# A change to a kernel

A Trainium2 kernel in raw Bass. Each change is traced through the code before it is run; then its result is given, and at the end why.

## The inputs

From the reference program:

~~~python
D_MODEL = 1024
BATCH = 1
SEQ = 512
DEPTH = 2
GRID_W = 64
CTX_LEN = 256
N_MOD = 9
D_FF = 2816
MACARON = 0.5
A_HEADS = 8
QK_NOPE = 64
QK_ROPE = 32
V_DIM = 64
Q_RANK = 384
KV_RANK = 256
A_WIDTH = A_HEADS * V_DIM
ATTN_SCALE = 1.0 / math.sqrt(QK_NOPE + QK_ROPE)
ROPE_BASE = 10000.0
Q_BLOCK = 128
CHUNK = 128
B_GROUPS = 4
B_GROUP_CH = 128
B_WIDTH = B_GROUPS * B_GROUP_CH
OFF_KV = Q_RANK
OFF_KR = Q_RANK + KV_RANK
OFF_B = OFF_KR + QK_ROPE
IN_E = OFF_B + 2 * B_WIDTH
CONV_W = 31
LN_EPS = 1e-5
RMS_EPS = 1e-6
ALPHA = (2 * DEPTH) ** 0.25
BETA = (8 * DEPTH) ** -0.25
N_EVEN = (DEPTH + 1) // 2
N_ODD = DEPTH // 2
_first_inputs = first_inputs
_narrow_inputs = first_inputs
DEPTH_2 = 1
GLA_HEADS = 4
GLA_DK = 128
GLA_DV = 128
GLA_RANK = 16
GLA_TAU = 16.0
GLA_CHUNK = 16
DIL_PATTERNS = ((128, 1), (512, 4), (2048, 16))
DIL_GROUPS = 3
DIL_HEADS = 4
DIL_DH = 128
DIL_BLOCK = 128
N_GROUPS = 4
EXPERTS_PER_GROUP = 8
N_EXPERTS = N_GROUPS * EXPERTS_PER_GROUP
TOP_K = 2
def setup_inputs(seed=0):
    out = dict(first_inputs(seed))
    for name, value in second_inputs(seed + 1).items():
        if name != "x":
            out[name + "_2"] = value
    return out
def setup_inputs(seed=0):
    import zlib
    import numpy as np
    out = dict(_drawn_inputs(seed))
    spreads = {}
    factors = {'gla_out_norm_g_2': 3.579,
     'dil_q_norm_g_2': 8.0,
     'dil_k_norm_g_2': 8.0,
     'b_branch_gate_2': 8.0,
     'b_router_group_2': 6.793,
     'b_router_expert_2': 6.36,
     'norm2_g_2': 2.827}
    for name, (base, spread) in spreads.items():
        noise = np.random.default_rng([zlib.crc32(name.encode()), seed]).standard_normal(out[name].shape)
        drawn = base * np.exp(spread * noise) if base else spread * noise
        out[name] = jnp.asarray(drawn.astype(out[name].dtype))
    for name, factor in factors.items():
        out[name] = (out[name] * factor).astype(out[name].dtype)
    return out
~~~

## The kernel

This version passes the check below. Parts that the changes do not touch are left out, as marked.

~~~python
import math
from contextlib import ExitStack
import concourse.bass as bass
from concourse import mybir
P = 128
ACT = mybir.ActivationFunctionType
ALU = mybir.AluOpType
AXX = mybir.AxisListType.X
F32 = mybir.dt.float32
F32R = mybir.dt.float32r
U32 = mybir.dt.uint32
I32 = mybir.dt.int32
D = 1024
KD = D // P
S = 512
# ... lines 16 to 25 left out
HEADS = 8
# ... lines 27 to 38 left out
EXPERTS = 32
# ... lines 40 to 42 left out
SLOTS = 4
# ... lines 44 to 86 left out
class WeightRing:
# ... lines 88 to 90 left out
        self.used = {}
    def plan(self, bodies, tail, source, per=SLOTS):
        self.sections.append((self.total, per, bodies, tail, source))
        self.total += per * bodies + tail
    def _load(self, sp, n, i, r):
        base, per, _, _, source = self.sections[n]
# ... lines 97 to 100 left out
        elif base + per * i + r >= SLOTS:
            before = base + per * i + r - SLOTS
# ... lines 103 to 110 left out
        for n, (base, per, bodies, tail, _) in enumerate(self.sections):
# ... lines 112 to 129 left out
    def ahead(self, sp, *used):
# ... lines 131 to 133 left out
        base, per, bodies, tail, _ = self.sections[self.entered - 1]
# ... lines 135 to 170 left out
def plan_weights(k):
# ... lines 172 to 227 left out
    def merge(view, i, r):
# ... lines 229 to 247 left out
def load_and_modulate(k, chosen, gate_rows):
    nc, a, W = k.nc, k.a, k.weights
    NT = T0 // P
    with ExitStack() as st:
# ... lines 252 to 275 left out
        def _(sp):
            for name in FIRST:
                sp.dma_start(vec[COLUMN[name]:COLUMN[name] + KD, 0, :], k.flat[name]).then_inc(s_first, 16)
            sp.dma_start(k.ident[:], a["k_ident"]).then_inc(s_con, 16)
# ... lines 280 to 283 left out
        def _(pool):
            pool.memset(k.ones[:], 1.0).then_inc(s_clear, 1)
# ... lines 286 to 301 left out
        def _(pe):
# ... lines 303 to 324 left out
            pe.transpose(half(6)[:, 512 - 2 * KD:512], vec[0:2 * KD, 0, :], k.ident[0:2 * KD, 0:2 * KD]).then_inc(s_vt, 1)
# ... lines 326 to 378 left out
        def _(dve):
# ... lines 380 to 410 left out
            dve.wait_ge(s_vc, 2)
# ... lines 412 to 417 stand in the diff
        for at, width in halves:
# ... lines 419 to 421 left out
def ffn_stage(k, name, l, s, idx, segments, extra=None, norm=None, gate=None):
    nc, W = k.nc, k.weights
    T = sum(n for _, _, n in segments)
# ... lines 425 to 428 left out
    with ExitStack() as st:
# ... lines 430 to 447 left out
        G, U, Y = k.PS[0:2], k.PS[2:4], k.PS[0:2]
        CREDIT = 2
        @block.sync
        def _(sp):
            def used(first, n):
# ... lines 453 to 466 left out
        def _(pe):
# ... lines 468 to 513 left out
            def columns(i, n, steps):
                before = sum(extras_of(n, extra)[:steps[0]])
                for q in range(before, before + sum(extras_of(n, extra)[c] for c in steps)):
                    pe.wait_ge(s_acc, i * (A * KD * conds) + (q + 1) * KD * conds)
                    for half in range(2):
                        j = i * (2 * A) + (2 * (extra.first + q) + half)
                        for w in range(conds):
                            out = cols[:, j:j + 1, w] if isinstance(j, int) else cols[:, bass.ds(j, 1), w]
                            ins = pe.matmul(out, acc[:, q % slots, w, half * P:(half + 1) * P], k.ones[:, 0:1], start=True, stop=True)
                    ins.then_inc(s_col, 1)
            if gate:
                chosen, rows = gate
# ... lines 526 to 531 stand in the diff
        @block.scalar
        def _(act):
# ... lines 534 to 537 left out
            def group(i, n, last=False):
                for c in range(n + 4):
                    if c < n:
                        for b in range(2):
                            f = 2 * (c // 2) + b
                            if c % 2 == 0:
# ... lines 544 to 546 left out
                                act.activation(tmp[:, b, :], G[b][:, 0:T], ACT.Silu).then_inc(s_silu, 1)
# ... lines 548 to 569 left out
        def _(dve):
# ... lines 571 to 576 left out
            def group(i, n, last=False):
                for c in range(n + 4):
                    for b in range(2):
# ... lines 580 to 589 left out
                        elif c % 2:
                            dve.wait_ge(s_silu, i * FG + (f + 1))
                            dve.wait_ge(s_tile, i * (2 * CH) + (2 * c + b + 1))
                            dve.tensor_tensor(tmp[:, b, :], tmp[:, b, :], U[b][:, 0:T], ALU.mult).then_inc(s_mul, 1)
                            dve.wait_ge(s_fhi, i * FG + (f + 1))
                            dve.tensor_tensor(f_lo[:, f, :], tmp[:, b, :], f_hi[:, f, :].bitcast(F32), ALU.subtract).then_inc(s_flo, 1)
                    before = sum(extras_of(n, extra)[:c])
# ... lines 597 to 661 left out
class Boundary:
    def __init__(self, k, st, name, ledger, columns, bufs, operand, keeps=True, **changed):
# ... lines 664 to 668 left out
        self.base = dict(ledger.done)
# ... lines 670 to 675 stand in the diff
    def wait(self, eng, what, n, u):
# ... lines 677 to 679 left out
    def wait_added(self, eng, n, u):
        self.wait(eng, "added", n, u)
    def wait_columns(self, eng):
        eng.wait_ge(self.ledger.cols, self.nth)
    def bank(self, u, m):
        r = 4 * u + m % 3
        return self.k.PS[r // 2][:, 512 * (r % 2):512 * (r % 2) + HALF]
# ... lines 687 to 690 left out
        return self.source[:, kk, HALF * u:HALF * u + HALF]
# ... lines 692 to 700 stand in the diff
        self.wait(act, "centred", kk + 1, u)
# ... lines 702 to 720 left out
    def dve_centre(self, dve, u, kk):
        if kk == 0:
            self.wait(dve, "mean", 1, u)
# ... lines 724 to 730 left out
    def dve_rs(self, dve, u):
        self.wait(dve, "var", 1, u)
# ... lines 733 to 791 left out
class Activated(Boundary):
# ... lines 793 to 795 left out
    def wait_added(self, eng, n, u):
        eng.wait_ge(self.finished, n)
# ... lines 798 to 806 left out
    def act_square(self, act, u, kk):
        self.wait(act, "centred", kk + 1, u)
        if u and kk == 0:
            self.wait(act, "var", 1, 0)
        self.inc(act.activation(self.sq[:, kk, :], self.x(u, kk), ACT.Square), "squared", u)
    def dve_rs(self, dve, u):
        self.wait(dve, "var", 1, u)
# ... lines 814 to 829 left out
        self.inc(dve.tensor_tensor(self.h_lo[:, kk, at], self.z[:, kk % 4, :], self.h_hi[:, kk, at].bitcast(F32), ALU.subtract), "lo", u)
class Twice(Boundary):
# ... lines 832 to 841 left out
    def act_square(self, act, u, kk):
        if u and kk == 0:
            self.wait(act, "var", 2, 0)
# ... lines 845 to 856 left out
    def dve_rs_again(self, dve, u):
        self.wait(dve, "var", 2, u)
# ... lines 859 to 881 left out
class Opening:
    def region(self, w, c):
        return w[:, SLOT * (c % 2):SLOT * (c % 2) + SLOT]
    def pe_head(self, pe, nb, during):
        k = self.k
        for u in range(2):
            for c in range(2):
                hi, lo = (wide(self.region(w, c)) for w in (self.w_hi, self.w_lo))
# ... lines 890 to 895 stand in the diff
                        bank = k.PS[2 * c + b][:, 512 * u:512 * u + HALF]
# ... lines 897 to 901 left out
class Ffn(Opening):
# ... lines 903 to 916 left out
        self.loads = 2 + FGS * self.per + len(group_loads(FREST, extra))
# ... lines 918 to 929 left out
    def sync(self, sp):
        def used(first, n):
# ... lines 932 to 938 left out
    def pe_columns(self, pe, i, n, steps):
        before = sum(extras_of(n, self.extra)[:steps[0]])
# ... lines 941 to 956 left out
    def pe_chunk(self, pe, i, n, c, x_ready=None):
        k = self.k
        G, U, Y = k.PS[0:2], k.PS[2:4], k.PS[0:2]
        pe.wait_ge(self.s_lo, i * CH + (c + 1))
        rows = KD if c < n else n
        hi, lo = (wide(self.region(w, c), 256, rows) for w in (self.w_hi, self.w_lo))
        x_hi, x_lo = (self.h_hi, self.h_lo) if c < n else (self.f_hi, self.f_lo)
        bank = (Y if c >= n else U if c % 2 else G)
# ... lines 965 to 1026 left out
    def act_gate(self, act, i, c, halves=False):
        k = self.k
        for b in range(2):
            f = 2 * (c // 2) + b
            tmp = self.tmp[:, b, :]
            if c % 2 == 0:
# ... lines 1033 to 1035 left out
                G = by_bank(k.PS[b]) if halves else k.PS[b][:, 0:S]
                act.activation(split_halves(tmp) if halves else tmp, G, ACT.Silu).then_inc(self.s_silu, 1)
# ... lines 1038 to 1040 left out
    def act_group(self, act, i, n, last=False, first=False, tail=False):
# ... lines 1042 to 1069 left out
    def dve_gate(self, dve, i, c, halves=False):
        k = self.k
        for b in range(2):
# ... lines 1073 to 1076 left out
            cut, U = (split_halves(tmp), by_bank(k.PS[2 + b])) if halves else (tmp, k.PS[2 + b][:, 0:S])
# ... lines 1078 to 1089 left out
    def dve_modulation(self, dve, i, n, c):
        before = sum(extras_of(n, self.extra)[:c])
# ... lines 1092 to 1105 left out
    def dve_group(self, dve, i, n, last=False, first=False, tail=False, between=lambda c: None):
# ... lines 1107 to 1134 left out
class Projection:
# ... lines 1136 to 1140 left out
        self.loads = 4
    PIECES = 2
# ... lines 1143 to 1150 left out
    def bank(self, nb, u, x):
        return self.k.PS[0][:, 512 * x + HALF * u:512 * x + HALF * u + HALF] if x < 2 else nb.bank(u, x)
# ... lines 1153 to 1160 left out
    def dve_first(self, dve, x):
# ... lines 1162 to 1173 left out
        hi, lo = (wide(self.region(w, 0)) for w in (self.w_hi, self.w_lo))
# ... lines 1175 to 1203 left out
class Convolution(Opening):
    def __init__(self, k, st, name, bufs, base, Y, out, tmp, diag):
# ... lines 1206 to 1210 left out
        self.s_diag, self.s_tap, self.s_acc, self.s_out = sem("diagonals"), sem("taps"), sem("sums"), sem("convolved")
        self.loads = 8
# ... lines 1213 to 1228 left out
        hi, lo = (wide(self.region(w, c)) for w in (self.w_hi, self.w_lo))
# ... lines 1230 to 1237 left out
    def bank(self, m):
        return self.k.PS[m % 4][:, 512:1024]
    def pe_taps(self, pe, m):
# ... lines 1241 to 1243 left out
        if m >= 4:
            pe.wait_ge(self.s_out, m - 3)
# ... lines 1246 to 1249 left out
    def act_diagonals(self, act, upto):
        for n in range(self.n_diag, upto):
# ... lines 1252 to 1254 left out
            act.activation(self.diag[:, n % 8, :], self.k.ident[:], ACT.Copy, scale=self.wdw((n - self.first_diag[m]) * KD + m)).then_inc(self.s_diag, 1)
# ... lines 1256 to 1300 left out
    def dve_taps(self, dve, q, during):
# ... lines 1302 to 1305 left out
        last = {}
        for step in range(TAPS - min(ON_PE[m] for m in pair)):
            for m in pair:
# ... lines 1309 to 1314 left out
                else:
                    dve.wait_ge(self.s_acc, last[m])
# ... lines 1317 to 1322 left out
    def dve_out(self, dve, tiles):
        for m in tiles:
            dve.wait_ge(self.s_tap, self.first_diag[m + 1])
            dve.tensor_tensor(self.out[:, m, 0:S], self.bank(m), self.out[:, m, 0:S], ALU.add).then_inc(self.s_out, 1)
# ... lines 1327 to 1344 left out
class Halves:
# ... lines 1346 to 1351 left out
        self.loads = 4
# ... lines 1353 to 1367 left out
    def pe_half(self, pe, before, nb, u, during):
        for j, c in enumerate(self.ORDER[u]):
            pe.wait_ge(self.s_lo[c], 1)
            hi, lo = (wide(self.region(part, c)) for part in range(2))
            def step(b, kk):
# ... lines 1373 to 1375 left out
                if kk == KD - 1:
# ... lines 1377 to 1382 stand in the diff
                    step(1, kk)
# ... lines 1384 to 1392 left out
class Gates(Opening):
    def __init__(self, k, st, name, bufs, base, out):
# ... lines 1395 to 1397 left out
        self.s_hi, self.s_lo, self.s_tile, self.s_out = sem("weights_hi"), sem("weights_lo"), sem("tiles"), sem("gates")
        self.loads = 2
# ... lines 1400 to 1408 left out
    def act_out(self, act):
        for m in range(4):
            act.wait_ge(self.s_tile, m + 1)
            act.activation(split_halves(self.out[:, m, :]), by_bank(self.k.PS[m]), ACT.Silu).then_inc(self.s_out, 1)
        act.wait_ge(self.s_out, 4)
def centre_and_square(dve, nb, u, during=lambda kk: None):
# ... lines 1415 to 1420 left out
def scale_and_split(dve, nb, u, during=lambda kk: None):
# ... lines 1422 to 1428 left out
    def __init__(self, nb, gate, order, bank, following, first=0, done=None, free=(4, 6), sums=(3, 4, 1), adds=None):
        self.nb, self.gate, self.order, self.bank, self.following, self.first = nb, gate, order, bank, following, first
# ... lines 1431 to 1456 left out
        nb, following = self.nb, self.following
# ... lines 1458 to 1473 left out
        nb, m = self.nb, self.order[u][x]
# ... lines 1475 to 1510 left out
        nb = self.nb
# ... lines 1512 to 1520 left out
        nb, following = self.nb, self.following
# ... lines 1522 to 1541 left out
        nb, following = self.nb, self.following
# ... lines 1543 to 1564 left out
        self.nb, self.following, self.after, self.order = nb, following, after, [list(range(KD))] * 2
# ... lines 1566 to 1581 left out
        nb = self.nb
# ... lines 1583 to 1595 left out
        nb, after = self.nb, self.after
# ... lines 1597 to 1612 left out
def trunk(k, room, operand, gates):
    nc, W = k.nc, k.weights
    with ExitStack() as st:
# ... lines 1616 to 1623 left out
        def base(stage):
            at.append(at[-1] + stage.loads)
            return stage
        of_col = lambda n, first=0: k.col[:, COLUMN[n] + first:COLUMN[n] + first + KD]
        n01 = Modulated(k, st, "n01", ledger, 0, 2, 8, norm_bufs, operand)
        n02 = Modulated(k, st, "n02", ledger, 1, 0, 16, norm_bufs, operand)
# ... lines 1630 to 1636 stand in the diff
            conv_out = convolved.enter_context(nc.sbuf_tensor("trunk_convolved", [P, KD, S], F32))
            spare = [convolved.enter_context(nc.sbuf_tensor(f"trunk_spare{i}", [P, SLOT], F32R)) for i in range(2)]
# ... lines 1639 to 1647 left out
        last = base(Gates(k, st, "g_gates", in_bufs, at[-1], gates))
        cn.source, cn.finished = conv_out, conv.s_out
# ... lines 1650 to 1667 left out
        def _(pool):
# ... lines 1669 to 1673 left out
            for kk in range(KD):
                n10.pool_rescale(pool, kk)
            to_back.pool(pool)
            to_three.pool(pool)
# ... lines 1678 to 1683 stand in the diff
            def through(stage, over):
# ... lines 1685 to 1700 left out
            to_back.pe_first_half(pe)
# ... lines 1702 to 1707 stand in the diff
            out.act_first(act, 0)
# ... lines 1709 to 1714 left out
            n01.wait(act, "tiles", 2, 1)
# ... lines 1716 to 1734 left out
        def _(dve):
# ... lines 1736 to 1765 left out
            n10.wait_kept(dve)
# ... lines 1767 to 1771 left out
def running_sum(dve, k, T, m, wait_tile, done):
# ... lines 1773 to 1775 left out
    before = k.X[:, 0, 0:T] if m == 1 else k.x_sum[:, 0:T]
    dve.tensor_tensor(k.x_sum[:, 0:T], before, k.X[:, m, 0:T], ALU.add).then_inc(done, 1)
# ... lines 1778 to 1780 left out
class InputNorm:
    def __init__(self, k, st, segments, z, squares, idx):
# ... lines 1783 to 1788 left out
        (self.s_mean, self.s_cen, self.s_sq, self.s_var, self.s_rs, self.s_root, self.s_cols, self.s_z, self.s_rescaled, self.s_chain,
         self.s_acc) = (
            sem("mean"), sem("centred"), sem("squared"), sem("var"), sem("rs"), sem("root"), sem("columns"), sem("scaled"), sem("rescaled"),
            sem("chain"), sem("square_sums"))
        self.mu, self.var = k.PS[0][:, 0:T0], k.PS[1][:, 0:T0]
    BY_DVE = 4
    def steps(self):
# ... lines 1796 to 1804 stand in the diff
            if kk >= self.BY_DVE:
                ins = pe.matmul(self.var[:, S:T0], self.k.ones[:], self.sq[:, kk % 2, S:T0], start=kk == self.BY_DVE, stop=kk == KD - 1)
            ins.then_inc(self.s_var, 1)
            if kk == self.BY_DVE:
                pe.wait_ge(self.s_acc, self.BY_DVE - 1)
                pe.matmul(self.var[:, S:T0], self.k.ones[:], self.ssq, start=False, stop=False)
# ... lines 1811 to 1831 left out
        for which, _, _ in self.segments:
# ... lines 1833 to 1839 left out
    def dve_centre(self, dve):
# ... lines 1841 to 1846 left out
        dve.tensor_scalar(self.R[:], self.var, 1.0 / D, LN_EPS, ALU.mult, ALU.add).then_inc(self.s_rs, 1)
# ... lines 1848 to 1876 left out
class Parts:
# ... lines 1878 to 1882 left out
        self.loads, self.ready = [], ready or loaded
# ... lines 1884 to 1890 left out
        for n, (x, kt) in enumerate(sources):
# ... lines 1892 to 1899 left out
    def chunk(self, kt=KD, cols=256):
# ... lines 1901 to 1906 left out
        x_hi, x_lo, _ = self.rhs[0]
        kt = self.rows[chunk]
        hi, lo = (wide(w[:, chunk % 2, :], 256, kt) for w in (self.w_hi, self.w_lo))
# ... lines 1910 to 1926 left out
        x_hi, x_lo, _ = self.rhs[0]
# ... lines 1928 to 1937 left out
        x_hi, x_lo, _ = self.rhs[0]
# ... lines 1939 to 1959 left out
    PIECES = 2
    def wait_chunk(self, pe, s, chunk, kk):
        last = self.PIECES - 1
        if chunk == 0 and kk % (self.rows[0] // self.PIECES) == 0:
            pe.wait_ge(s.w_lo, kk * self.PIECES // self.rows[0] + 1)
        elif chunk and kk == 0:
            pe.wait_ge(s.w_lo, chunk + 1 + last)
# ... lines 1967 to 1970 left out
    def product(self, chunk, m, source=0, first=False, width=S):
        x_hi, x_lo, at = self.rhs[source]
        kt = self.rows[chunk]
        hi, lo = (wide(w[:, chunk % 2, :], 256, kt) for w in (self.w_hi, self.w_lo))
        def pe_part(pe, bank, s):
            for kk in range(kt):
                self.wait_chunk(pe, s, chunk, kk)
                if first and source == 0 and self.loads:
# ... lines 1979 to 1983 left out
                ins = split_product(pe, bank, hi[:, kk, m * P:(m + 1) * P], lo[:, kk, m * P:(m + 1) * P],
# ... lines 1985 to 1991 stand in the diff
    by_dve = [j for j, job in enumerate(jobs) if job.dve]
# ... lines 1993 to 1995 left out
    with ExitStack() as st:
# ... lines 1997 to 2000 left out
        if parts:
            s.x_hi, s.x_lo, s.w_hi, s.w_lo = sem("x_hi"), sem("x_lo"), sem("w_hi"), sem("w_lo")
            s.x_loads = [sem(f"x_load{n}") for n in range(len(parts.loads) // 2)]
# ... lines 2004 to 2041 left out
        def _(sp):
# ... lines 2043 to 2048 left out
            elif used:
                k.weights.ahead(sp, *[(lambda i, r, u=u: (s.out, u[SLOTS * i + r])) for u in used])
        @block.tensor
        def _(pe):
            if loads and pe_needs_loads:
                pe.wait_ge(s.load, 16 * len(loads))
            def bank_free(pe, j):
                if j >= banks:
                    if jobs[j - banks].dve:
                        pe.wait_ge(s.dve, count(by_dve, j - banks))
                    else:
# ... lines 2060 to 2065 stand in the diff
                if tail and j == 1:
# ... lines 2067 to 2072 stand in the diff
                chunk_hi(act, 0)
                if norm:
# ... lines 2075 to 2078 left out
                if tail:
                    tail.act_logs(act)
# ... lines 2081 to 2086 left out
            for j, job in enumerate(jobs):
                if tail and j == 0:
                    act.wait_ge(tail.s_done, ST)
# ... lines 2090 to 2159 left out
def even_mixer(k, room):
    nc, a = k.nc, k.a
    BOTH = [(0, 0, S), (1, S, C)]
    with ExitStack() as st:
# ... lines 2164 to 2174 left out
        later = [(g, a["e_sgu_g"].partition_broadcast(P), s_sgu), (b, a["e_sgu_b"].partition_broadcast(P), s_sgu),
# ... lines 2176 to 2178 left out
        with ExitStack() as inner:
# ... lines 2180 to 2251 left out
            for m in range(4):
# ... lines 2253 to 2259 stand in the diff
        with ExitStack() as heads:
            sb = lambda n, shape: heads.enter_context(nc.sbuf_tensor(n, shape, F32))
            QT, KT = sb("QT", [P, HEADS, S]), sb("KT", [P, HEADS, T0])
            V = heads.enter_context(nc.sbuf_tensor("V", [P, T0 // P, HEADS, 2 * VD], F32R))
            even_heads(k, QT, KT, V, AB, CQ, CKV, KR, UT, VT, WS, BS, rope, swap, s_heads)
            latent_attention(k, QT, KT, V, AB, *PT)
def even_heads(k, QT, KT, V, AB, CQ, CKV, KR, UT, VT, WS, BS, rope, swap, loaded):
    nc, a = k.nc, k.a
    QUAD = HEADS // 2
    with ExitStack() as st:
        sb = lambda n, shape: st.enter_context(nc.sbuf_tensor(n, shape, F32))
        WST, t1, QR = sb("WST", [P, 4, P]), sb("rot", [P, 2, S]), sb("q_rope", [P, 2, S])
        jobs = []
# ... lines 2273 to 2278 left out
        def swap_key(pe, bank, s):
            pe.wait_ge(loaded, 64)
            return pe.matmul(bank[NOPE:QK, 0:S], swap[NOPE:QK, NOPE:QK], KR[NOPE:QK, 0, 0:S], start=True, stop=True)
        jobs.append(Job(swap_key, dve=rotate(KR[NOPE:QK, 0, 0:S], NOPE, QK, 0)))
# ... lines 2283 to 2340 left out
        jobs.append(Job(turn, act=lambda act, bank, s: act.activation(WST[:].rearrange("p g i -> p (g i)"), bank[:, 0:512], ACT.Copy)))
# ... lines 2342 to 2354 left out
        def spread(pool, s):
            pool.wait_ge(s.dve, 1)
# ... lines 2357 to 2363 stand in the diff
    N = NK * HEADS
    with ExitStack() as st:
# ... lines 2366 to 2374 left out
        T = lambda n: k.PS[2][:, 512 * (n % 2):512 * (n % 2) + 512]
# ... lines 2376 to 2378 left out
        def _(pe):
            def scores(n):
# ... lines 2381 to 2384 left out
                    ins = pe.matmul(k.PS[n % 2][:, at:at + w], QT[0:QK, h, q * P:(q + 1) * P], KT[0:QK, h, at:at + w], start=True, stop=True)
# ... lines 2386 to 2391 stand in the diff
                if n >= 2:
                    pe.wait_ge(s_lo, n - 1)
                for q in range(4):
                    ins = pe.transpose(T(n)[:, q * P:(q + 1) * P], Pr(4 * h + q)[:, kt * P:(kt + 1) * P], k.ident[:])
                ins.then_inc(s_t, 1)
            def pv(n):
# ... lines 2398 to 2408 left out
                else:
# ... lines 2410 to 2415 stand in the diff
                h, kt = divmod(n, NK)
                if kt < 4 and h + 1 < HEADS:
                    scores(4 * h + 4 + kt)
                if n < N:
# ... lines 2420 to 2425 stand in the diff
                dve.wait_ge(s_sc, n + 1)
# ... lines 2427 to 2499 left out
def second_block(k, room, out, stop):
    nc = k.nc
    k.h_dram = [nc.dram_tensor(f"normed_input{i}", (P, KD, S), F32R).ap() for i in range(2)]
    with ExitStack() as st:
        R, OG = (room[:, at:at + GH * S].rearrange("p (h t) -> p h t", h=GH) for at in (0, GH * S))
        with ExitStack() as early:
            alibi_room = early.enter_context(nc.sbuf_tensor("alibi_room", [P, 2 * KD * S], F32))
        with ExitStack() as inner:
            operand = [inner.enter_context(nc.sbuf_tensor(f"operand_{n}", [P, KD, S], F32R)) for n in ("hi", "lo")]
# ... lines 2509 to 2512 left out
            tail = ScanTail(k, OG)
# ... lines 2514 to 2533 left out
class Decays:
# ... lines 2535 to 2538 left out
        self.before = {g: sb(f"decay_before_in_{g}", [P, N]) for g in self.LEVELS}
        self.behind = {g: sb(f"decay_behind_in_{g}", [P, N]) for g in self.LEVELS}
# ... lines 2541 to 2544 left out
    def dve_products(self, dve, link, Z):
# ... lines 2546 to 2552 left out
        for g in self.LEVELS[1:]:
            half = self.whole[g // 2][:].rearrange("p (n u) -> p n u", u=2)
            spread = lambda u: half[:, :, u:u + 1].broadcast_to([P, GH * NCH // g, g // 2])
            before, behind = ([cut(x[m], g) for m in (g // 2, g)] for x in (self.before, self.behind))
# ... lines 2557 to 2566 left out
def linear_attention(k, operand, R, OG, tail):
    nc, a = k.nc, k.a
    with ExitStack() as st:
# ... lines 2570 to 2579 left out
        with ExitStack() as inner:
# ... lines 2581 to 2626 left out
            def levels(h):
                def dve_part(dve, bank, s):
# ... lines 2629 to 2636 left out
                    for g, q, kk in ((2, q_pair, k_pair), (4, q_quad, k_quad)):
                        tokens = lambda x: x.rearrange("p (n c i) -> p n c i", c=g, i=GC)
                        among = lambda x, u: x.rearrange("p (n u c i) -> p n u c i", u=2, c=g, i=GC)[:, :, u, :, :]
                        dve.tensor_tensor(tokens(q[:, h, :]), among(Q[:, h, :], 1), decays.of(decays.before[g], h, g, 1), ALU.mult)
                        ins = dve.tensor_tensor(tokens(kk[:, h, :]), among(KE[:, h, :], 0), decays.of(decays.behind[g], h, g, 0), ALU.mult)
                    return ins
                return dve_part
            for of_act, of_dve in ((query, summed), (key, levels)):
                for h in range(GH):
                    if h % 2 == 0:
# ... lines 2647 to 2653 stand in the diff
                                 (masks[:], a["k_chunk_masks"].rearrange("w p q -> p w q"))],
                          later_loads=[(kept.bitcast(F32), part[:].bitcast(F32), s_kept) for kept, part in zip(k.h_dram, operand)])
        gla_scan(k, dict(near=(Q, K), behind=KE, pair=(q_pair, k_pair), quad=(q_quad, k_quad), tile=(Z, E)), V, decays.whole[8], masks, R, OG, tail)
# ... lines 2657 to 2687 left out
def gla_scan(k, parts, V, of_tile, masks, R, OG, tail):
# ... lines 2689 to 2691 left out
    with ExitStack() as st:
# ... lines 2693 to 2695 left out
        tail.first = sb("first_roots", [P, 2, GH, P])
# ... lines 2697 to 2699 left out
        s_sq, s_sum, s_ln, s_gated = sem("squared"), tail.s_sum, tail.s_ln, tail.s_gated
# ... lines 2701 to 2706 left out
        (q_near, k_near), behind, (q_pair, k_pair), (q_quad, k_quad), (q_tile, k_tile) = (
            parts[n] for n in ("near", "behind", "pair", "quad", "tile"))
        heads = lambda x, t: x[:, :, tok(t)]
        @block.tensor
        def _(pe):
# ... lines 2712 to 2746 left out
            def sums(t):
# ... lines 2748 to 2750 left out
                pe.matmul(tail.sums(t), k.ones[:], sq[:, t % 2, :, :].rearrange("p h t -> p (h t)"), start=True, stop=True).then_inc(s_sum, 1)
# ... lines 2752 to 2815 left out
def dilated_projection(k, operand, dil, tail):
    nc, a = k.nc, k.a
    w = a["w_in_2"][0]
    with ExitStack() as st:
        sb = lambda n, shape: st.enter_context(nc.sbuf_tensor(n, shape, F32))
        parts = Parts(k, st, "d_in", ready=operand)
# ... lines 2822 to 2825 left out
        jobs, summed, scaled = [], [], []
# ... lines 2827 to 2862 left out
        for g in range(GROUPS):
            for dst, name in ((dil["q"], "dil_q_norm_g_2"), (dil["k"], "dil_k_norm_g_2")):
                for m in range(4):
# ... lines 2866 to 2871 left out
                    pending = now
# ... lines 2873 to 2879 stand in the diff
    N = GH * ST
# ... lines 2881 to 2884 left out
    with ExitStack() as st:
# ... lines 2886 to 2900 left out
        T = lambda j: k.PS[2][:, 512 * (j % 2):512 * (j % 2) + 512]
        O = lambda n: k.PS[3][:, 512 * (n % 2):512 * (n % 2) + P]
        @block.tensor
        def _(pe):
            def scores(n):
# ... lines 2906 to 2911 stand in the diff
                    pe.matmul(B(j)[:, 0:kn * P], dil["q"][g * GH + h][:, t * P:(t + 1) * P], dil["k"][g * GH + h][:, k0 * P:(k0 + kn) * P],
                              start=True, stop=True).then_inc(s_sc, 1)
            def turn(n, c):
# ... lines 2915 to 2920 left out
                for i in range(len(part)):
                    ins = pe.transpose(T(j)[:, i * P:(i + 1) * P], SC[:, n % 3, (4 * c + i) * P:(4 * c + i + 1) * P], k.ident[:])
                ins.then_inc(s_t, 1)
            def output(n, c):
# ... lines 2925 to 2928 left out
                for i, (g, kt) in enumerate(tiles[t][4 * c:4 * c + 4]):
                    x = 4 * c + i
                    ins = pe.matmul(O(n), dil["v"][:, g, kt, h * P:(h + 1) * P], PT[:, n % 2, x * P:(x + 1) * P],
# ... lines 2932 to 2937 stand in the diff
                if n + 2 < N:
# ... lines 2939 to 2941 left out
                for c in range(max(turns, outputs)):
                    if c < turns:
# ... lines 2944 to 2949 stand in the diff
            dve.tensor_scalar(rqs[:], rqs[:], P ** -0.5, None, ALU.mult).then_inc(s_rq, 1)
# ... lines 2951 to 3017 left out
def merge_branches(k, OG, OA, MX):
    nc = k.nc
    b = norm_columns(k, "b_branch_gate_2")
    with ExitStack() as st:
        sb = lambda n, shape: st.enter_context(nc.sbuf_tensor(n, shape, F32))
        G, t1 = sb("branch_gates", [P, 2, 2, S]), sb("branch_tmp", [P, 2, S])
        parts = Parts(k, st, "merge", (OG, GH), (OA, GH), loaded=k.h_dram)
        jobs, gate_job = [], {}
        for c in range(4):
            pair = (2 * c, 2 * c + 1)
            for x in range(2):
                w = parts.chunk()
                for m in pair:
                    def gate(act, bank, s, m=m, x=x):
                        if m >= 2:
                            act.wait_ge(s.dve, 4 * (m // 2 - 1) + m % 2 + 2 * x + 1)
                        return act.activation(G[:, m % 2, x, :], bank[:, 0:S], ACT.Sigmoid, bias=b(KD * x + m))
                    gate_job[m, x] = len(jobs)
                    jobs.append(Job(parts.product(w, m % 2, first=m == 0 and x == 0), act=gate, chunk=w))
            for x in range(2):
                w = parts.chunk(GH)
                for m in pair:
                    def mix(dve, bank, s, m=m, x=x):
                        dve.wait_ge(s.act, s.acts_before(gate_job[m, x]))
                        if x == 0:
                            return dve.tensor_tensor(MX[:, m, :], bank[:, 0:S], G[:, m % 2, 0, :], ALU.mult)
# ... lines 3044 to 3050 stand in the diff
    k.rows_dram = nc.dram_tensor("normed_rows", (S, D), F32).ap()
# ... lines 3052 to 3074 left out
def project_and_route(k, MX, XR, XG, gates, last_gates, pairs, ids, tokens):
# ... lines 3076 to 3078 left out
    with ExitStack() as st:
# ... lines 3080 to 3084 left out
        before, eid, gid = sb("rt_before", [P, P]), sb("rt_expert_ids", [P, EXPERTS]), sb("rt_gid", [P, EXPERTS])
# ... lines 3086 to 3092 left out
        hot, both, sel = sb("rt_hot", [P, 2, ST, EXPERTS]), sb("rt_both", [P, ST, EXPERTS]), sb("rt_sel", [P, 2, ST, EXPERTS])
# ... lines 3094 to 3102 left out
        s_whi, s_wlo, s_xhi, s_xlo, s_out, s_add, s_xg, s_sq, s_sum, s_ss, s_var, s_root, s_rt = (
# ... lines 3104 to 3110 left out
        bank = lambda m: k.PS[m % 4][:, 0:512]
# ... lines 3112 to 3115 left out
        PIECES = 2
        pieces = lambda n: [slice(SLOT * x // PIECES, SLOT * (x + 1) // PIECES) for x in range(PIECES)] if n == 0 else [slice(0, SLOT)]
        @block.sync
        def _(sp):
# ... lines 3120 to 3123 left out
            sp.dma_start(before[:], a["k_before"]).then_inc(s_ld, 16)
# ... lines 3125 to 3135 left out
        def _(pe):
            def logits(m):
                if m == 0:
                    pe.wait_ge(s_ld, 16 * 7)
                pe.wait_ge(s_xg, m + 1)
# ... lines 3141 to 3146 stand in the diff
                if m >= 4:
                    pe.wait_ge(s_add, m - 3)
# ... lines 3149 to 3155 left out
                ins.then_inc(s_out, 1)
# ... lines 3157 to 3190 left out
        def _(act):
            def chunk_hi(n):
                raw = W.take(act)
                if n >= 2:
                    act.wait_ge(s_out, 2 * n - 2)
# ... lines 3196 to 3228 left out
        def _(dve):
# ... lines 3230 to 3245 left out
            for m in range(KD):
                dve.wait_ge(s_out, m + 1)
# ... lines 3248 to 3344 left out
def experts(k, XR, XG, pairs, ids, tokens, gates, last_gates, out):
    nc = k.nc
    raw, landed = k.raw, k.raw_landed
    with ExitStack() as st:
# ... lines 3349 to 3375 left out
        XP, G, U, Y, HP = k.PS[0], k.PS[1][:, 0:512], k.PS[1][:, 512:1024], k.PS[2], k.PS[3][:, 0:512]
# ... lines 3377 to 3381 left out
        def _(sp):
            def loads(m, u, chunks):
# ... lines 3384 to 3449 left out
        def _(pe):
# ... lines 3451 to 3488 left out
            def step(m, u, more=True):
# ... lines 3490 to 3499 left out
                up(U, m, u, UP[0])
                up(U, m, u, UP[1], 1 if more else 3)
            for j in range(2 * ST):
                t, half = divmod(j, 2)
                for c in range(4):
                    ins = pe.transpose(XRT(j)[:, c * P:(c + 1) * P], k.X[:, 4 * half + c, t * P:(t + 1) * P], k.ident[:])
                ins.then_inc(s_xr, 1)
# ... lines 3507 to 3516 stand in the diff
            with pe.Fori(0, n) as m:
                step(m, 1)
# ... lines 3519 to 3524 stand in the diff
            for t in range(ST):
# ... lines 3526 to 3531 left out
        def _(act):
# ... lines 3533 to 3539 left out
            def turned_x(m, u):
# ... lines 3541 to 3543 left out
                act.activation(x_hi[:, u % 2, :, :], XP[:].rearrange("p (k s) -> p k s", k=KD), ACT.Copy).then_inc(s_xh, 1)
            def silu(m, u):
# ... lines 3546 to 3548 left out
                act.activation(SL[:], G, ACT.Silu).then_inc(s_silu, 1)
# ... lines 3550 to 3594 left out
        def _(dve):
# ... lines 3596 to 3604 left out
            def hidden(m, u):
# ... lines 3606 to 3610 left out
                dve.tensor_tensor(HE[:].rearrange("p (f q) -> p q f", f=4), by_rows(SL[:]), by_rows(U), ALU.mult).then_inc(s_he, 1)
# ... lines 3612 to 3675 left out
def build(nc, a, out, stop=None):
# ... lines 3677 to 3686 left out
    for name, _ in VECTORS:
        if name not in k.flat:
            k.flat[name] = flat(a[name], "o (k p) -> (o k) p")
    with ExitStack() as st:
        sb = lambda n, shape, dt=F32: st.enter_context(nc.sbuf_tensor(n, shape, dt))
        k.ident, k.ones = sb("ident", [P, P]), sb("ones", [P, P])
# ... lines 3693 to 3701 left out
        k.PS = [st.enter_context(nc.psum_tensor(f"banks{i}", [P, 1024], F32)) for i in range(4)]
# ... lines 3703 to 3751 left out
    parts = [x[..., :first], x[..., first:]]
# ... lines 3753 to 3770 left out
~~~

## The check

Each version is built for the chip and then run in the instruction-level simulator with its race detector on. The run must end, and the outputs must be finite and agree with the reference within bounds. A version can fail by a data race, a semaphore race, a deadlock, NaN or inf, wrong values, a read of memory that it has not written, or a refusal by the build. The simulator fills memory that was never written with NaN and refuses most reads of bytes that still belong to an earlier tile.

## Change 1, to the kernel above

~~~diff
--- before.py
+++ after.py
@@ -412,6 +412,11 @@
             finish_modulation(dve, link, k.mod[0], cols, k.b_mod(0), 0, 2, 2)
             dve.wait_ge(s_done, 2 * FIRST_MOD)
             link(dve.tensor_copy(gate_rows[:, 512:1024], half(5)))
+def idle_products(k, pe, bank, n):
+    for _ in range(n):
+        pe.matmul(bank[:, 0:P], k.ident[:], k.ones[:], start=True, stop=True)
+def unread(k):
+    return k.PS[2][:, 7 * P:]
 def split_product(pe, bank, w_hi, w_lo, x_hi, x_lo, halves, start, stop):
     passes = ((w_hi, x_hi), (w_hi, x_lo), (w_lo, x_hi))
     for n, (w, x) in enumerate(passes):
@@ -526,6 +531,7 @@
                 for m in range(KD):
                     ins = pe.matmul(cols[:, 8 * (idx + 2) + m, :], rows[0:34, m * P:(m + 1) * P], chosen[0:34, :], start=True, stop=True)
                 ins.then_inc(s_gcol, 1)
+            idle_products(k, pe, G[0], 6)
             with pe.Fori(0, FGS) as i:
                 group(i, FG)
             group(FGS, FREST)
@@ -670,6 +676,7 @@
         for n, count in STEPS.items():
             ledger.done[n] += changed.get(n, count)
         ledger.norms += 1
+        self.idle = dict(mean=0, var=0, lo=(0, 0))
         self.nth = ledger.norms
         self.kept_before = ledger.n_kept
         ledger.n_kept += KD if keeps else 0
@@ -692,9 +699,14 @@
     def half(self, u):
         return slice(HALF * u, HALF * u + HALF)
     def pe_mean(self, pe, u):
+        if u == 0 and self.idle["mean"]:
+            self.wait_added(pe, KD - 2, u)
+            idle_products(self.k, pe, self.bank(u, 2), self.idle["mean"])
         self.wait(pe, "summed", KD - 1, u)
         self.inc(pe.matmul(self.sums(u)[0], self.k.ones[:], self.k.x_sum[:, self.half(u)], start=True, stop=True), "mean", u)
     def pe_var(self, pe, u):
+        if u == 0:
+            idle_products(self.k, pe, self.bank(u, 0), self.idle["var"])
         self.wait(pe, "acc", KD - 1, u)
         self.inc(pe.matmul(self.sums(u)[1], self.k.ones[:], self.ssq, start=True, stop=True), "var", u)
     def act_square(self, act, u, kk):
@@ -890,6 +902,8 @@
                 at = nb.half(u)
                 pe.wait_ge(self.s_lo, c + 1)
                 nb.wait_added(pe, KD, u if c == 0 else 1)
+                if c == 0:
+                    idle_products(k, pe, k.PS[0][:, 512 * u:], nb.idle["lo"][u])
                 for kk in range(KD):
                     nb.wait(pe, "lo", kk + 1, u)
                     for b in range(2):
@@ -1377,6 +1391,7 @@
                     nb.inc(ins, "tiles", u)
             if j == 0:
                 before.wait_added(pe, KD, u)
+                idle_products(nb.k, pe, nb.bank(u, 0), before.idle["lo"][u])
                 for kk in range(KD):
                     before.wait(pe, "lo", kk + 1, u)
                     step(0, kk)
@@ -1630,7 +1645,13 @@
         n10 = Modulated(k, st, "n10", ledger, 1, 1, 24, norm_bufs, operand, of_col("o_b_out"))
         cn = Activated(k, st, "c_n", ledger, (of_col("o_ln_g"), of_col("o_ln_b")), norm_bufs, operand)
         n11 = Modulated(k, st, "n11", ledger, 1, 2, 32, norm_bufs, operand)
+        for n in (n01, n02, n10):
+            n.idle["var"] = 6
+        n10.idle["lo"] = (4, 0)
+        cn.idle["lo"] = (20, 0)
+        n11.idle.update(mean=5, lo=(4, 0))
         n12 = Twice(k, st, "n12", ledger, (of_col("ln_g", 40), of_col("ln_b", 40)), norm_columns(k, "norm1_g_2"), norm_bufs, operand)
+        n12.idle["lo"] = (20, 15)
         with ExitStack() as hidden:
             f_hi, f_lo = (hidden.enter_context(nc.sbuf_tensor(f"trunk_{n}", [P, FG, S], F32R)) for n in ("hidden_hi", "hidden_lo"))
         with ExitStack() as convolved:
@@ -1678,6 +1699,7 @@
             to_last.pool_sums(pool)
         @block.tensor
         def _(pe):
+            idle_products(k, pe, k.PS[0], 14)
             out.pe_first(pe, n01)
             out.pe_rest(pe, n01, lambda u, x, kk: to_one.pe_in_tail(pe, u, x, kk))
             to_one.pe_head(pe)
@@ -1702,6 +1724,7 @@
             to_back.pe_second_half(pe)
             to_three.pe_head(pe)
             through(three, to_last)
+            idle_products(k, pe, unread(k), 5)
         @block.scalar
         def _(act):
             out.act_x(act, 0)
@@ -1796,9 +1819,11 @@
         return [(*segment, kk) for segment in self.segments for kk in range(KD)]
     def pe(self, pe):
         halves = ((0, S), (S, C))
+        idle_products(self.k, pe, unread(self.k), 5)
         for at, n in halves:
             ins = pe.matmul(self.mu[:, at:at + n], self.k.ones[:], self.k.x_sum[:, at:at + n], start=True, stop=True)
         ins.then_inc(self.s_mean, 1)
+        idle_products(self.k, pe, unread(self.k), 13)
         for kk in range(KD):
             pe.wait_ge(self.s_sq, kk + 1)
             ins = pe.matmul(self.var[:, 0:S], self.k.ones[:], self.sq[:, kk % 2, 0:S], start=kk == 0, stop=kk == KD - 1)
@@ -1985,7 +2010,7 @@
                                     x_hi[:, kk, :], x_lo[:, kk, :], self.halves(width), kk == 0, kk == kt - 1)
             return ins
         return pe_part
-def product_stage(k, name, jobs, used=(), pool=None, dve_first=None, dve_last=None, loads=(), pe_needs_loads=True, parts=None, later_loads=(), tail=None):
+def product_stage(k, name, jobs, used=(), pool=None, dve_first=None, dve_last=None, loads=(), pe_needs_loads=True, parts=None, later_loads=(), tail=None, ahead=0, behind=0):
     nc = k.nc
     banks = 4
     by_act = [j for j, job in enumerate(jobs) if job.act]
@@ -2060,6 +2085,7 @@
                         pe.wait_ge(s.act, count(by_act, j - banks))
             if norm:
                 norm.pe(pe)
+            idle_products(k, pe, unread(k), ahead)
             s.bank_free, s.bank = bank_free, lambda j: k.PS[j % banks]
             for j, job in enumerate(jobs):
                 bank_free(pe, j)
@@ -2067,6 +2093,7 @@
                     tail.pe_banks_free(pe)
                 s.now = j
                 job.pe(pe, k.PS[j % banks], s).then_inc(s.out, 1)
+            idle_products(k, pe, unread(k), behind)
         @block.scalar
         def _(act):
             if parts:
@@ -2253,7 +2280,7 @@
                 if m % 2 == 0:
                     w = parts.chunk()
                 jobs.append(Job(parts.product(w, m % 2), chunk=w, act=gelu(m), dve=(statistics, centred, gained, shifted)[m]))
-            product_stage(k, "e_in", jobs, used=[0, 3, 5], parts=parts, later_loads=later)
+            product_stage(k, "e_in", jobs, used=[0, 3, 5], parts=parts, later_loads=later, ahead=26, behind=5)
         outer = st.enter_context(ExitStack())
         sb = lambda n, shape: outer.enter_context(nc.sbuf_tensor(n, shape, F32))
         AB = room[:, 0:KD * S].rearrange("p (k t) -> p k t", k=KD)
@@ -2357,7 +2384,7 @@
             for h in range(HEADS):
                 pool.tensor_copy(KT[NOPE:QK, h, :], KR[NOPE:QK, 0, :])
         product_stage(k, "e_heads", jobs, used=[[after_first, after_q], [after_kv]], pool=spread,
-                      dve_first=lambda dve, s: dve.wait_ge(loaded, 64))
+                      dve_first=lambda dve, s: dve.wait_ge(loaded, 64), ahead=4, behind=5)
 def latent_attention(k, QT, KT, V, AB, P_hi, P_lo):
     nc = k.nc
     NK = T0 // P
@@ -2386,6 +2413,8 @@
                 ins.then_inc(s_sc, 1)
             def turn(n):
                 h, kt = divmod(n, NK)
+                if kt == 0 and h in (0, HEADS - 1):
+                    idle_products(k, pe, unread(k) if h == 0 else k.PS[0][:, 7 * P:], 5)
                 if kt == 0:
                     pe.wait_ge(s_pa, 2 * h + 2)
                     pe.wait_ge(s_pd, 2 * h + 2)
@@ -2410,6 +2439,7 @@
                     low()
                     ins = high()
                 ins.then_inc(s_pv, 1)
+            idle_products(k, pe, unread(k), 4)
             for q in range(4):
                 scores(q)
             for n in range(N + LAG):
@@ -2420,6 +2450,7 @@
                     turn(n)
                 if n >= LAG:
                     pv(n - LAG)
+            idle_products(k, pe, k.PS[0][:, 7 * P:], 4)
         @block.vector
         def _(dve):
             def top(n):
@@ -2647,7 +2678,7 @@
                         w = parts.chunk()
                     jobs.append(Job(parts.product(w, h % 2), chunk=w, act=of_act(h), dve=of_dve(h)))
             jobs += parts.token_jobs(lambda t: None, lambda t: lambda act, bank, s: act.activation(V[:, t, :], bank[:, 0:S], ACT.Copy))
-            product_stage(k, "g_in", jobs, used=[0, 1, 5], parts=parts, pe_needs_loads=False,
+            product_stage(k, "g_in", jobs, used=[0, 1, 5], parts=parts, pe_needs_loads=False, ahead=6,
                           dve_first=lambda dve, s: decays.dve_prepare(dve),
                           dve_last=lambda dve, s: dve.wait_ge(s_kept, 32),
                           loads=[(WA[0:GC, :], a["w_gla_a2_2"][0]), (reset[:], a["k_reset"]),
@@ -2873,7 +2904,7 @@
                     i += 1
             jobs += parts.token_jobs(lambda t, g=g: lambda dve, bank, s: dve.tensor_copy(dil["v"][:, g, t, :], bank[:, 0:S]))
         norm(*pending)
-        product_stage(k, "d_in", jobs, used=[0, 4, 6, 10, 12, 16], parts=parts, tail=tail)
+        product_stage(k, "d_in", jobs, used=[0, 4, 6, 10, 12, 16], parts=parts, tail=tail, ahead=5, behind=5)
 ALIBI = GROUPS * GH * S
 def dilated_scores(k, dil, shared, OA):
     nc = k.nc
@@ -2906,6 +2937,8 @@
                 h, t = divmod(n, ST)
                 for g in range(GROUPS):
                     j = GROUPS * n + g
+                    if j == 4:
+                        idle_products(k, pe, unread(k), 5)
                     if j >= 4:
                         pe.wait_ge(s_bias, j - 3)
                     k0, kn = keys[t][g][0], len(keys[t][g])
@@ -2932,6 +2965,7 @@
                                     start=x == 0, stop=x == len(tiles[t]) - 1)
                 if c == lumps[t] - 1:
                     ins.then_inc(s_o, 1)
+            idle_products(k, pe, unread(k), 5)
             scores(0)
             scores(1)
             for n in range(N + 1):
@@ -2944,6 +2978,7 @@
                         turn(n, c)
                     if c < outputs:
                         output(n - 1, c)
+            idle_products(k, pe, unread(k), 4)
         @block.vector
         def _(dve):
             dve.wait_ge(s_root, 2)
@@ -3044,7 +3079,7 @@
                         s.link(dve, dve.tensor_tensor(t1[:, m % 2, :], bank[:, 0:S], G[:, m % 2, 1, :], ALU.mult))
                         return dve.tensor_tensor(MX[:, m, :], t1[:, m % 2, :], MX[:, m, :], ALU.add)
                     jobs.append(Job(parts.product(w, m % 2, 1 + x, first=m == 0), dve=mix, chunk=w))
-        product_stage(k, "merge", jobs, used=[0], parts=parts)
+        product_stage(k, "merge", jobs, used=[0], parts=parts, ahead=26, behind=5)
 EMPTY = 1 << 15
 def mixture(k, MX, out):
     nc, a = k.nc, k.a
@@ -3141,6 +3176,7 @@
                 ins = pe.matmul(LOGITS, WR[:, m, :], MX[:, m, :], start=m == 0, stop=m == KD - 1)
                 if m == KD - 1:
                     ins.then_inc(s_lg, 1)
+            idle_products(k, pe, bank(0), 14)
             for m in range(KD):
                 if m:
                     pe.wait_ge(s_wlo, m // 2 + PIECES)
@@ -3507,10 +3543,12 @@
             pe.wait_ge(s_xra, ST)
             pe.wait_ge(s_xrd, ST)
             turn_x(0, 0)
+            idle_products(k, pe, G, 20)
             pe.wait_ge(s_xl, 1)
             up(G, 0, 0, GATE[0])
             up(G, 0, 0, GATE[1], 3)
             turn_x(0, 1)
+            idle_products(k, pe, U, 12)
             up(U, 0, 0, UP[0])
             up(U, 0, 0, UP[1])
             n = last_pair(pe)
@@ -3519,6 +3557,7 @@
                 step(m, 2)
             step(n, 1, more=False)
             turn_h(n, 2)
+            idle_products(k, pe, XP, 11)
             down(n, 2, DOWN[0])
             down(n, 2, DOWN[1])
             pe.wait_ge(s_hot, 1)
~~~

### Trace

1. Hunks in order.
- 412: new `idle_products` (matmul of `k.ident` by `k.ones` into `bank[:, 0:P]`, no increment) and `unread(k)` = `PS[2][:, 896:1024]`, in the second bank of `PS[2]`.
- 526: 6 idle products into `G[0]` = `PS[0]`.
- 670, 692, 890, 1377, 1630: `self.idle` counts, with idle products in `pe_mean`, `pe_var`, `pe_head` and `pe_half`.
- 1678, 1702: trunk start into `PS[0]`, trunk end into `unread`.
- 1796: `InputNorm.pe`, 5 and 13 into `unread`.
- 1985 to 2093: `ahead` and `behind` in `product_stage`; 2253, 2357, 2647, 2873, 3044 give values.
- 2386 to 2450: `latent_attention`, `unread` and `PS[0][:, 896:]`.
- 2906 to 2978: `dilated_scores`, `unread`.
- 3141: route, `bank(0)`. 3507, 3519: experts, `G`, `U`, `XP`.

2. Operand legality. `k.ident` and `k.ones` are [P, P] F32 in SBUF; the output is 128 fp32 columns of PSUM. `PS[2][:, 896:]` begins 384 columns into its 512-column bank and ends at its end, so no output crosses a bank. The first writers are the `sp.dma_start(k.ident[:], ...)` and `pool.memset(k.ones[:], 1.0)` of `load_and_modulate`; every added call is in a later stage. Both operands are used by matmuls and transposes in stages already present. Legal and written.

3. Hazards to test at each place: bytes someone still needs; a group left open in the bank, since `start=True` clears its bits over the bank (the Trainium skill, PSUM page); another engine in the bank. Row tiles apart, two PE writes are in order, since MATMULs complete in program order.

4. `ffn_stage`, `G[0]`. No `InputNorm` runs here: its `mu`, `PS[0][:, 0:T0]`, belongs to `product_stage`. Can centring still read `mu`? `norm.pe` is called only in `product_stage`, so no centring reads `mu` in this stage. Group 0 then starts `PS[0]` afresh. Closed on what is printed.

5. `pe_mean`, only `n11` with 5. `bank(0, 2)`: r = 2, `PS[1][:, 0:256]`. Tiles 0..7 take m % 3, so bank 2 holds tiles 2 and 5. `wait_added(pe, 6, 0)` covers tile 5; tiles 6 and 7 are in banks 0 and 1. The wait precedes `summed >= 7`, which needs those additions anyway, so no cycle arises. Closed by `KD - 2`.

6. `pe_var`, `n01`, `n02`, `n10` with 6: `bank(0, 0)` = bank 0. `pe_mean(0)` comes before and waits for seven running sums, hence all eight additions of half 0. `Projection.bank` puts x = 0, u = 1 at `PS[0][:, 256:512]`, the same bank. Could it still be unread? Tile x = 3 of half 0 takes bank 0 again, so x = 0 must have been taken out by then; half 1's later tiles use r = 4..6. The exact wait is left out. No printed line contradicts it.

7. `pe_head`: for c = 0 the idle target `PS[0][:, 512*u:]` is the bank that c = 0, b = 0 starts next. It stands after `nb.wait_added(pe, KD, u)`, so half u's product tiles are out. `pe_half`: `before.wait_added` for `cn` is `finished >= KD`, so convolution banks are out; target `nb.bank(u, 0)` begins with the first step anyway. With u = 1 only `n12` has a count, 15, into bank 1. For u = 0, c = 0 the group opened earlier is in bank 0; no open group shares bank 1. `j == 0` in `pe_half` precedes the steps. Closed.

8. `self.idle` is set in `Boundary.__init__`; `n.idle[...]` comes after each construction, and all keys exist. `update(mean=5, lo=(4, 0))` keeps `var`. Closed.

9. Trunk end. The last products are the gates; `act_out` reads `by_bank(PS[m])`. For m = 2 that means columns 0:256 and 512:768, following `PS[2*c + b][:, 512*u:512*u + HALF]`. The idle target is 896:1024 of the same bank, with no wait on `s_out`. Bytes are disjoint, and no group is open. Is the bank shared with ACT? Yes, and the PSUM page says a PE write and an ACT read in one bank and quadrant collide on silicon even at disjoint columns. Whether the check applies this per bank or per byte is not printed. One clue: `ffn_stage` reads `U[b][:, 0:T]` with T summed over segments. If T is 768, all eight banks carry products, and the `cols` written under `columns` share one with them. The definition of `cols` is left out, so this is a clue only. This place stays a residual risk.

10. `product_stage`. Ordinary jobs use `bank[:, 0:S]`, the other bank of `PS[2]`. Wide T0 jobs reach 768, below 896, so bytes never meet. In `e_in` the last four jobs have width S, and `bank_free` orders the previous users of each `PS`. `behind` follows the last group, so no sum is open. `InputNorm` holds `PS[0]` and `PS[1]`; `unread` misses both. Location of its columns is left out.

11. `d_in`, `ahead=5`, with `tail`. `tail.pe_banks_free(pe)` is called at j == 1, after the idle products. Do the tail's sums lie in `PS[2]`? `tail.sums` is left out. A first wait at j == 1 fits `PS[1]`, as a tail living only in `PS[2]` could wait at j == 2; it does not exclude both. A second residual risk.

12. `latent_attention`, N = 48. Start, and turn 0: `T(1)` unused, so free. Turn 42 (h = 7, kt = 0): target `PS[0][:, 896:]`, before `pe.wait_ge(s_pa, 16)`. Score 30 sits in `PS[0][:, 0:768]`, issued at n = 38; the lines that read it are left out. Bytes 896.. are outside; its group is complete, both `start` and `stop` being true. Same bank question as step 9. At the end `pv(47)` has consumed all probabilities, so `PS[0]` is spent.

13. `dilated_scores`. `unread` is `T(odd)` columns 384:512, which are read. At j = 4 (n = 1, g = 1) both `scores(0)` and `scores(1)` precede the first `turn`, so nothing is there. At the end `output(N - 1, c)` has used every `PT` piece, made from `T`; its wait is left out, but the product needs those copies. Closed.

14. Route: `bank(0)` before m = 0, first use of that bank among the outputs. Experts: `s_xra`, `s_xrd` at ST each cover all 2 * ST turned tiles before `G`; `U` is before its first `up`; final `XP` comes after `step(n, 1, more=False)` with no further `turn_x`, whose `up` products need both x parts split out of `XP`. Closed.

15. Weighing. No printed line shows bytes overwritten while needed, a group cleared, or a new cycle; the added waits are weaker than those behind them. Riskiest is step 12, idle writes in a bank that softmax reads; at byte level it closes by `at + w` ending at 768 against `7 * P` = 896. A bank-level detector would make it, or step 9, a data race. The forecast is a pass, with B as the main alternative.

Verdict before the run: it passes the check (chance of passing: 66 in 100).

### Result

The version failed with a data race.

~~~text
PsumBankConflict: PSUM bank conflict (core 0): Activation READ(banks2) and the earlier PE WRITE(banks2) both use PSUM bank 5, partitions 0-31, and nothing orders them: the earlier instruction is PE instruction #11549 and engine Activation is only synchronized with PE instructions through #11541.
Prior Instruction I-15517 :  PE Matmult out=[dt.float32@banks2_set+896:[[1024, 128], [1, 128]]] in=[dt.float32@ones_set:[[128, 128], [1, 128]], dt.float32@ident_set:[[128, 128], [1, 128]]] start_tensor_calc=True stop_tensor_calc=True tile_size=(128, 128) tile_position=(0, 0) 
Current Instruction I-16926 : ACT Activation wait:S[g_gates_tiles]>=3 out=[dt.float32@room_set+1024:[[4336, 128], [1, 512]]] in=[dt.float32@banks2_set:[[1024, 128], [512, 2], [1, 256]], 0, 1, 0] func=ActivationFunctionType.Silu  update:S[g_gates_gates]++1
~~~

## Trying a fix

Step 9 found this. The earlier PE write of the message, `banks2_set+896` in bank 5, is `idle_products(k, pe, unread(k), 5)` at the trunk end. The Activation waits only for `g_gates_tiles` at 3 and reads 256 columns in each bank. PE #11549 follows #11541 unordered.

~~~diff
--- before.py
+++ after.py
@@ -1725,5 +1725,6 @@
             to_three.pe_head(pe)
             through(three, to_last)
-            idle_products(k, pe, unread(k), 5)
+            pe.wait_ge(last.s_out, 1)
+            idle_products(k, pe, k.PS[0], 5)
         @block.scalar
         def _(act):
~~~

The first `Silu` of `act_out` reads both banks of `PS[0]` and increments `s_out`, so the wait orders that read before the idle writes. It needs only tile 1, issued earlier, so no cycle arises. The later gates read `PS[1]` to `PS[3]`. The `latent_attention` write of step 12 likely ran before this stage without a report. What remains is a conflict hidden behind the first, most likely in `d_in`, where the tail's banks are left out. Chance of passing: 80 in 100.

The patched version passed the check.

The run confirms that the ordered idle products pass, and no second conflict showed in `d_in`; the patched version was not run on a chip. The patch cures the fault: all 5 products stay, giving up only their freedom to start before the first `Silu`. "PE #11549 follows #11541 unordered" is loose: PE keeps its own order, and the unordered pair is #11549 and the Activation. The order of stages was a guess at left-out lines.

## Why change 1 failed

The deciding rule is the PSUM page's in the Trainium skill: guard PSUM by bank × quadrant, not by byte. Before the change, the wait on `s_tile` was enough, because no PE write of the trunk to that bank came after the gate tile that the `Silu` waits for; the gates' own products are left out, and this follows from the bank pattern of `pe_head`.

A chip could be harmed: the page reports `PSUM_COLLISION`, status 1004 and wrong data for colliding readers, disjoint columns included, whenever the two overlap.

The trace in hindsight. Step 9 had the right pair, with "no wait on `s_out`", and it cited the collision rule. It then called the checker's granularity not printed and leaned on `ffn_stage`. Yet the page it had just cited gives the rule per bank and quadrant, disjoint columns included, and that was reason enough to count the unordered pair as a failure. The `ffn_stage` clue proves nothing, since two engines may share a bank when a semaphore orders them.

Step 15 repeats the error by closing on 768 against 896, and ranks step 12 as riskiest although step 9 had an unordered pair. Steps 10 and 12 argue from bytes too ("bytes never meet"). Their lines stand unchanged in the patched version, which passed, so the check found no conflict there; the byte argument is still not the reason.

To carry over. When a PE write without a wait is added to spare PSUM columns, find every ScalarE or VectorE access in the same 2 KiB bank and quadrant and name the semaphore or barrier that orders it; disjoint columns do not help.
